# A change to a kernel

A Trainium2 kernel in Tile for eight cores. Each change is traced through the code before it is run; then its result is given, and at the end why.

## The inputs

From the reference program:

~~~python
D_MODEL = 1024
BATCH = 1
SEQ = 256
DEPTH = 4
N_MIXERS = 4
D_FF = 2816
EPS = 1e-6
MASK_VALUE = -1e30
DIL_PATTERNS = ((128, 1), (512, 4), (2048, 16))
N_GROUPS_A = len(DIL_PATTERNS)
HEADS_PER_GROUP = 8
HEAD_DIM_A = 64
ATTN_WIDTH = HEADS_PER_GROUP * HEAD_DIM_A
BAND_BLOCK = 64
CONV_WIDTH = 31
FOURIER_GROUPS = 4
FOURIER_GROUP_DIM = D_MODEL // FOURIER_GROUPS
GLA_HEADS = 4
GLA_DK = D_MODEL // 2
GLA_DV = D_MODEL
GLA_HEAD_K = GLA_DK // GLA_HEADS
GLA_HEAD_V = GLA_DV // GLA_HEADS
GLA_GATE_RANK = 16
GLA_TAU = 16.0
GLA_CHUNK = 64
N_ATTN_LAYERS = (DEPTH + 3) // 4
N_CONV_LAYERS = (DEPTH + 2) // 4
N_FOURIER_LAYERS = (DEPTH + 1) // 4
N_GLA_LAYERS = DEPTH // 4
kernel_name = "hybrid_interleaved_bidir_encoder"
F32 = jnp.float32
_drawn_inputs = setup_float32
def setup_float32(seed: int = 0) -> dict:
    key = jax.random.key(0)
    ks = iter(jax.random.split(key, 32))
    def nrm(shape, fan_in):
        return jax.random.normal(next(ks), shape, F32) * (fan_in ** -0.5)
    def gain(shape):
        return 1.0 + 0.02 * jax.random.normal(next(ks), shape, F32)
    def bias(shape, scale=0.02):
        return scale * jax.random.normal(next(ks), shape, F32)
    D = D_MODEL
    return {
        "x": jax.random.normal(next(ks), (BATCH, SEQ, D), F32),
        "norm_g": gain((DEPTH, 3, D)),
        "final_norm_g": gain((D,)),
        "ffn_w1": nrm((DEPTH, 2, D, D_FF), D),
        "ffn_w3": nrm((DEPTH, 2, D, D_FF), D),
        "ffn_w2": nrm((DEPTH, 2, D_FF, D), D_FF),
        "attn_w_qkv": nrm((N_ATTN_LAYERS, D, N_GROUPS_A * 3 * ATTN_WIDTH), D),
        "attn_w_o": nrm((N_ATTN_LAYERS, ATTN_WIDTH, D), ATTN_WIDTH),
        "conv_w_pw1": nrm((N_CONV_LAYERS, D, 2 * D), D),
        "conv_b_pw1": bias((N_CONV_LAYERS, 2 * D)),
        "conv_w_dw": nrm((N_CONV_LAYERS, CONV_WIDTH, D), CONV_WIDTH),
        "conv_b_dw": bias((N_CONV_LAYERS, D)),
        "conv_ln_g": gain((N_CONV_LAYERS, D)),
        "conv_ln_b": bias((N_CONV_LAYERS, D)),
        "conv_w_pw2": nrm((N_CONV_LAYERS, D, D), D),
        "conv_b_pw2": bias((N_CONV_LAYERS, D)),
        "fnet_w": nrm((N_FOURIER_LAYERS, D, D), D),
        "fnet_b": bias((N_FOURIER_LAYERS, D)),
        "gla_w_in": nrm((N_GLA_LAYERS, D, 2 * GLA_DK + 2 * GLA_DV), D),
        "gla_w_a1": nrm((N_GLA_LAYERS, 2, D, GLA_GATE_RANK), D),
        "gla_w_a2": nrm((N_GLA_LAYERS, 2, GLA_GATE_RANK, GLA_DK), GLA_GATE_RANK),
        "gla_b_a": bias((N_GLA_LAYERS, 2, GLA_DK), 0.1),
        "gla_norm_g": gain((N_GLA_LAYERS, GLA_DV)),
        "gla_w_o": nrm((N_GLA_LAYERS, GLA_DV, D), GLA_DV),
    }
def setup_float32(seed=0):
    import zlib
    import numpy as np
    out = dict(_drawn_inputs(seed))
    spreads = {}
    factors = {'final_norm_g': 2.773,
     'conv_b_pw1': 4.027,
     'conv_ln_g': 4.01,
     'conv_ln_b': 4.43,
     'conv_b_pw2': 2.822,
     'fnet_b': 3.279,
     'gla_b_a': 3.538,
     'gla_norm_g': 8.0}
    for name, (base, spread) in spreads.items():
        noise = np.random.default_rng([zlib.crc32(name.encode()), seed]).standard_normal(out[name].shape)
        drawn = base * np.exp(spread * noise) if base else spread * noise
        out[name] = __import__('jax').numpy.asarray(drawn.astype(out[name].dtype))
    for name, factor in factors.items():
        out[name] = (out[name] * factor).astype(out[name].dtype)
    return out
def setup_inputs():
    return {k: jnp.asarray(v).astype(jnp.bfloat16) for k, v in setup_float32(0).items()}
~~~

## The kernel

This version passes the check below. Parts that the changes do not touch are left out, as marked.

~~~python
import numpy as np
import ml_dtypes
from concourse import mybir
import concourse.bass as bass
BF = mybir.dt.bfloat16
F32 = mybir.dt.float32
U8 = mybir.dt.uint8
ACT = mybir.ActivationFunctionType
ALU = mybir.AluOpType
AX = mybir.AxisListType
GROUPS = [list(range(8))]
EPS = 1e-6
# ... lines 13 to 62 left out
    same = (j // 64) == (i // 64)
    return np.stack([same & (j <= i), same & (j > i)], axis=1).astype(np.uint8)
def kernel(tc, ins, outs):
    nc = tc.nc
    V, S, T, P, SP = nc.vector, nc.scalar, nc.tensor, nc.gpsimd, nc.sync
# ... lines 68 to 79 left out
    ):
        PB = {"up": 3, "y": 2, "m": 3}
        def bk(tag, name=None, dt=F32, n=512):
            return ps.tile([128, n], dt, tag=tag, bufs=PB[tag], name=name or tag)
# ... lines 84 to 86 left out
        def gate(inst, after):
            if after is not None:
                tc.add_manual_dep(
                    inst.ins, after.ins.name,
                    mybir.DependencyInfo(mybir.DependencyClass.Sync, mybir.DependencyReason.DATA),
                    reason="paced load")
        def load(dst, src, after=None):
            i = SP.dma_start(out=dst, in_=src)
            gate(i, after)
            return i
        mms, clock = [], [0.0]
        def MM(o, w, x, start, stop):
            m = T.matmul(o, w, x, start=start, stop=stop, skip_group_check=True)
            clock[0] += x.shape[-1] / 2000.0
            mms.append((clock[0], m))
            return m
# ... lines 103 to 113 left out
        def paced(pieces, lo=0.0, hi=0.95):
            cs = [cost(p[1]) for p in pieces]
            done, k = 0.0, 0
            for p, c in zip(pieces, cs):
# ... lines 118 to 121 left out
                load(p[0], p[1], mms[k][1])
            mms.clear()
            clock[0] = 0.0
        def warm(n):
            w = bk("m", "warm")
            for _ in range(n):
                T.matmul(w[:, 0:128], ones[:], ones[:], start=True, stop=True, skip_group_check=True)
        feed = []
        def drip(n, inst):
            for _ in range(min(n, len(feed))):
                p = feed.pop(0)
                load(p[0], p[1], inst)
        def follow(inst, first):
            tc.add_manual_dep(
                inst.ins, first.ins.name,
                mybir.DependencyInfo(mybir.DependencyClass.NoSync, mybir.DependencyReason.DATA),
                reason="send order")
        def now(pieces):
            for p in pieces:
                load(p[0], p[1])
        ident = wp.tile([128, 128], BF, name="ident")
        ones = wp.tile([128, 128], BF, name="ones")
        V.memset(ones[:], 1.0 / 1024)
        mones = wp.tile([128, 1], BF, name="mones")
        V.memset(mones[:], -1.0 / 1024)
        xs = wp.tile([128, 2, 1024], BF, name="xs", tag="sh1")
# ... lines 148 to 157 stand in the diff
            w1 = fw.tile([128, 8, 352], BF, name="w1")
            w3 = fw.tile([128, 8, 352], BF, name="w3")
            w2 = fw.tile([128, 3, 1024], BF, name="w2")
            s1 = ins["ffn_w1"][l, k].rearrange("(c p) f -> p c f", p=128)
            s3 = ins["ffn_w3"][l, k].rearrange("(c p) f -> p c f", p=128)
            ffw[n] = (w1, w3, w2)
            out = []
            for c in range(0, 8, 2):
                out.append((w1[:, c : c + 2], s1[:, c : c + 2]))
                out.append((w3[:, c : c + 2], s3[:, c : c + 2]))
            for c in range(3):
                r = min(128, 352 - c * 128)
# ... lines 170 to 176 stand in the diff
        load(vec1[0:12, :], ins["norm_g"].rearrange("l k (r p) -> r (l k) p", p=128)[bass.ds(pid, 1)][0])
        load(vec1[12:13, :], ins["final_norm_g"].rearrange("(r p) -> r p", p=128)[bass.ds(pid, 1)])
        vec2 = wp.tile([64, 128], BF, name="vec2")
        VO = {}
        def load_vecs():
            out = []
            r = 0
            def put(nm, n, src):
                nonlocal r
                VO[nm] = r
                out.append((vec2[r : r + n, :], src))
                r += n
            put("wdw", 31, ins["conv_w_dw"][0])
            bp = ins["conv_b_pw1"].rearrange("o (t r p) -> r (o t) p", t=2, p=128)
            put("bpw1", 2, bp[bass.ds(pid, 1)].rearrange("r t p -> (r t) p"))
            put("bdw", 1, ins["conv_b_dw"][:, :])
            put("lng", 1, ins["conv_ln_g"][:, :])
            put("lnb", 1, ins["conv_ln_b"][:, :])
            put("bpw2", 1, ins["conv_b_pw2"][:, :])
            put("fb", 1, ins["fnet_b"][:, :])
            put("ba", 2, ins["gla_b_a"][0])
            put("gn", 1, ins["gla_norm_g"][:, :])
            return out
        dist = wp.tile([128, 6, 256], BF, name="dist", tag="sh2")
        sdiag = wp.tile([128, 6, 128], BF, name="sdiag")
        wqkv = wp.tile([128, 8, 576], BF, name="wqkv", tag="sh3")
        wo = wp.tile([64, 1024], BF, name="wo", tag="sh4")
        def load_attn():
            out = []
            src = ins["attn_w_qkv"][0].rearrange("(c p) (t r d) -> r t p c d", p=128, r=8, d=64)
            order = [0, 3, 1, 4, 6, 7, 2, 5, 8]
            for n, t in enumerate(order):
                out.append((wqkv[:, :, n * 64 : n * 64 + 64], src[bass.ds(pid, 1), t][0]))
            for t in range(2):
                out.append((dist[:, t * 3 : t * 3 + 3, :], c_dist[:, t * 768 : t * 768 + 768].rearrange("p (a b) -> p a b", b=256)))
            out.append((wo[:], ins["attn_w_o"][0]))
# ... lines 213 to 215 left out
        def load_conv():
            out = []
            src = ins["conv_w_pw1"][0].rearrange("(c p) (t r d) -> r t p c d", p=128, r=8, d=128)
            for t in range(2):
                out.append((wpw1[:, :, t * 128 : t * 128 + 128], src[bass.ds(pid, 1), t][0]))
            src = ins["conv_w_pw2"][0].rearrange("(c p) d -> p c d", p=128)
# ... lines 222 to 226 left out
        def load_four():
            out = []
            src = ins["fnet_w"][0].rearrange("(c p) d -> p c d", p=128)
            for c in range(0, 8, 4):
                out.append((wf[:, c : c + 4], src[:, c : c + 4]))
# ... lines 232 to 235 left out
        gw = wp.tile([128, 8, 640], BF, name="gw", tag="sh3")
        ga1 = wp.tile([128, 8, 32], BF, name="ga1")
        ga2 = wp.tile([32, 256], BF, name="ga2")
        gwo = wp.tile([128, 1024], BF, name="gwo", tag="sh4")
        gmask = wp.tile([128, 2, 128], U8, name="gmask")
        def load_gla():
            out = []
            src = ins["gla_w_in"][0].rearrange("(c p) (r d) -> r p c d", p=128, d=128)
            idx = [head, head + 4, head * 2 + 8 + half, head * 2 + 9 - half, pid + 16]
            for n, t in enumerate(idx):
                for c in range(0, 8, 4):
                    out.append((gw[:, c : c + 4, n * 128 : n * 128 + 128], src[bass.ds(t, 1), :, c : c + 4][0]))
            for d in range(2):
                out.append((ga1[:, :, d * 16 : d * 16 + 16], ins["gla_w_a1"][0, d].rearrange("(c p) r -> p c r", p=128)))
                out.append((ga2[d * 16 : d * 16 + 16, d * 128 : d * 128 + 128], ins["gla_w_a2"][0, d]))
            out.append((gwo[:], ins["gla_w_o"][0]))
# ... lines 252 to 255 left out
        ones256 = wp.tile([128, 1], BF, name="ones256")
        V.memset(ones256[:], 1.0 / 256)
        mhalf = wp.tile([128, 2], F32, name="mhalf")
        V.memset(mhalf[:], -0.5)
        identf = wp.tile([128, 128], F32, name="identf")
        V.tensor_copy(identf[:], ident[:])
        HALF = range(2)
# ... lines 263 to 290 stand in the diff
            V.tensor_copy(gown[:, 0, :], pt[:, 0:13])
            V.tensor_scalar(gown[:, 1, :], pt[:, 0:13], 0.5, None, op0=ALU.mult)
            pt = bk("m", "xops", BF, 1024)
            for t in HALF:
                T.transpose(pt[:, t * 128 : t * 128 + 128], xo[:, t, :], ident[:])
            for t in HALF:
                h[t] = ac.tile([128, 128], F32, name=f"h{t}")
                V.tensor_copy(h[t][:], pt[:, t * 128 : t * 128 + 128])
        def own_g(n, half=0):
            return gown[:, half, n : n + 1]
        def rcol(parts):
            rc = ac.tile([128, 1], F32, name="rc", bufs=4)
            V.reduce_sum(rc[:], parts, AX.X)
            P.tensor_tensor(rc[:], rc[:], mhalf[:, 0:1], ALU.pow)
            return rc
        def brow(cols, name="rs", dt=F32):
            n = cols.shape[1]
            bp = bk("m", "bp")
            for i in range(n):
                MM(bp[:, i * 128 : i * 128 + 128], cols[:, i : i + 1].to_broadcast([128, 128]), identf[:], True, True)
# ... lines 311 to 317 stand in the diff
        def slot(part=2):
            if pending:
                for _ in range(part):
                    if next(pending[0], None) is None:
                        pending.clear()
                        break
        def scaled(base, gi):
            hp = ac.tile([128, 128], F32, name="hp", bufs=4)
            V.tensor_scalar(hp[:], base, own_g(gi), None, op0=ALU.mult)
            return hp
        def send_state(cc, t, src, scale, base, hp, gi, sems, dst, sqd):
            hg = ac.tile([128, 128], BF, name="hg", bufs=4)
            V.scalar_tensor_tensor(hg[:], src, own_g(gi, int(scale == 0.5)), hp[:], op0=ALU.mult, op1=ALU.add)
            hn = ac.tile([128, 128], F32, tag=f"h{t}", name=f"h{t}")
# ... lines 332 to 345 stand in the diff
            so = ac.tile([128, 1], F32, name="so", bufs=4)
            V.tensor_scalar(so[:], sp[:, 0:1], EPS / 8.0, None, op0=ALU.add)
            i2 = cc.remote_dma_broadcast_einops(sqd[:], so[:], remote_sem=sems[1], repeat="R p f -> S p (R f)")
            cc.wait_inc(sems[0], i1, acquire=[dst[:]])
            cc.wait_inc(sems[1], i2, acquire=[sqd[:]])
            h[t], hT[t], ssq[t] = hn, dst, sqd
        def out_tiles(t):
            dst = ac.tile([128, 8, 128], BF, tag=f"hT{t}", name=f"hT{t}")
            sqd = ac.tile([128, 8], F32, tag=f"ssq{t}", name=f"ssq{t}")
            return dst, sqd
        def evac(t, ys):
            y = ac.tile([128, 8, 128], BF, tag=f"ys{t}", name=f"ys{t}")
            V.tensor_copy(y[:, 0:4, :], ys[0][:].rearrange("p (c s) -> p c s", c=4))
            S.copy(y[:, 4:8, :], ys[1][:].rearrange("p (c s) -> p c s", c=4))
            return y
        def reduce_send(t, y, scale, gi):
            z = ac.tile([128, 8, 128], BF, tag=f"z{t}", name=f"z{t}")
            dst, sqd = out_tiles(t)
# ... lines 364 to 375 stand in the diff
        def direct_send(t, src, base, hp, gi):
            dst, sqd = out_tiles(t)
            with tc.collective(replica_groups=GROUPS, shared_outs=[dst[:], sqd[:]], sems=2, stream=f"s{t}") as cc:
                yield from send_state(cc, t, src, 1.0, base, hp, gi, cc.sems, dst, sqd)
        def out_mm(w, x):
            ys = [bk("y"), bk("y")]
            for d in range(8):
                MM(ys[d // 4][:, (d % 4) * 128 : (d % 4) * 128 + 128], w[:, d * 128 : d * 128 + 128], x, True, True)
            return ys
        def out_proj(t, ys, scale, gi, w0=14, w1=16):
            y = evac(t, ys)
            if t == 1:
                warm(w0)
                slot(1)
                warm(w1)
                slot()
            start(reduce_send(t, y, scale, gi))
        def ffn(gi, nl):
            w1, w3, w2 = ffw.pop(nl)
            def up_half(t, fi, cs):
                f0, fn = FT[fi]
                for c in cs:
                    MM(ups[fi][:fn, 0:128], w1[:, c, f0 : f0 + fn], hT[t][:, c, :], c == 0, c == 7)
                    MM(ups[fi][:fn, 128:256], w3[:, c, f0 : f0 + fn], hT[t][:, c, :], False, c == 7)
            def scale_up(fi):
                f0, fn = FT[fi]
                tt = ac.tile([128, 2, 128], BF, name="tt", bufs=4)
                V.tensor_tensor(tt[:fn], ups[fi][:fn, 0:256].rearrange("p (a s) -> p a s", a=2),
                                rs[:fn].to_broadcast([fn, 2, 128]), ALU.mult)
                sg = ac.tile([128, 128], BF, name="sg", bufs=4)
                S.activation(sg[:fn], tt[:fn, 0, :], ACT.Silu)
                return tt, sg
            def gate_up(fi, tt, sg):
                fn = FT[fi][1]
                V.tensor_tensor(act[:fn, fi, :], sg[:fn], tt[:fn, 1, :], ALU.mult)
            def down(fi):
                f0, fn = FT[fi]
                for d in range(8):
                    MM(ys[d // 4][:, (d % 4) * 128 : (d % 4) * 128 + 128], w2[:fn, fi, d * 128 : d * 128 + 128], act[:fn, fi, :],
                       fi == 0 and d % 4 == 0, fi == 2)
            for t in HALF:
# ... lines 417 to 428 stand in the diff
                gate_up(1, *s1)
                up_half(t, 2, range(4, 8))
                s2 = scale_up(2)
                ys = [bk("y"), bk("y")]
                down(0)
                slot()
                gate_up(2, *s2)
# ... lines 436 to 446 stand in the diff
                def sreg(t, o):
                    return sps[t][o // 2][:, (o % 2) * 256 : (o % 2) * 256 + 256]
                def put_bias(t):
                    for o, g in enumerate(GO):
                        for q in range(2):
                            MM(sreg(t, o), sdiag[:, g * 2 + q, :], dist[:, t * 3 + g, :], q == 0 and o != 1, False)
                qk = mp.tile([128, 4, 256], BF, name="qk", bufs=1)
                vs = mp.tile([128, 2, 192], BF, name="vs", bufs=1)
                def project(t):
                    put_bias(t)
                    s = slice(t * 128, t * 128 + 128)
                    rc = rcol(ssq[t][:])
                    ab = bk("m", "ab")
                    for c in range(8):
                        for i in range(2):
                            MM(ab[:, i * 128 : i * 128 + 128], wqkv[:, c, i * 128 : i * 128 + 128], hT[t][:, c, :], c == 0 and i == 0, c == 7)
                    cd = bk("m", "cd")
                    if t == 1:
                        for c in range(8):
                            for i in range(2):
                                MM(cd[:64, i * 128 : i * 128 + 128], wqkv[:, c, 256 + i * 64 : 320 + i * 64], hT[t][:, c, :], c == 0 and i == 0, c == 7)
                    rs = brow(rc[:])
                    r = rs[:, 0, :]
                    V.scalar_tensor_tensor(qk[:, 0, s], ab[:, 0:128], 0.125, r, op0=ALU.mult, op1=ALU.mult)
                    V.tensor_tensor(qk[:, 1, s], ab[:, 128:256], r, ALU.mult)
                    if t == 0:
                        slot(1)
                    else:
                        vals(t, rc)
                    if t == 0:
                      for c in range(8):
                        for i in range(2):
                            MM(cd[:64, i * 128 : i * 128 + 128], wqkv[:, c, 256 + i * 64 : 320 + i * 64], hT[t][:, c, :], c == 0 and i == 0, c == 7)
                    V.scalar_tensor_tensor(qk[:64, 2, s], cd[:64, 0:128], 0.125, r[:64], op0=ALU.mult, op1=ALU.mult)
                    V.tensor_tensor(qk[:64, 3, s], cd[:64, 128:256], r[:64], ALU.mult)
                    if t == 0:
                        slot()
                        vals(t, rc)
# ... lines 485 to 497 left out
                mx, pr, sm, dg, pT, tp, op, oT, ys = ([None, None] for _ in range(9))
# ... lines 499 to 504 left out
                for t in HALF:
                    pr[t] = mp.tile([128, 768], BF, name="pr")
                    sm[t] = mp.tile([128, 2], F32, name="smx")
# ... lines 508 to 545 left out
        def prep_vecs():
            pt = bk("m", "vps", BF, 1024)
# ... lines 548 to 561 left out
        def prep_four(units):
            for u in units:
                pt = bk("m", "abp")
# ... lines 565 to 571 left out
        def conv(gi):
            with tc.sbuf_pool(name="mp_conv", bufs=2, reuse_waits="tile") as mp:
                cv, zc, zq, zb, hb, zst, zT, var, ms = ([None, None] for _ in range(9))
                def glu(t):
                    rc = rcol(ssq[t][:])
                    up = bk("up", "cup")
# ... lines 578 to 595 left out
                def stats(t):
                    zst[t] = mp.tile([128, 8, 3], F32, name="zst")
                    with tc.collective(replica_groups=GROUPS, shared_outs=[zst[t][:]], sems=1, stream=f"s{t}") as cc:
# ... lines 599 to 602 left out
                        so = mp.tile([128, 3], F32, name="zso")
                        V.tensor_copy(so[:], st[:, 0:3])
                        i1 = cc.remote_dma_broadcast_einops(zst[t][:], so[:], remote_sem=cc.sems[0], repeat="R p f -> S p R f")
                        cc.wait_inc(cc.sems[0], i1, acquire=[zst[t][:]])
# ... lines 607 to 632 left out
                def gather(t, za):
                    with tc.collective(replica_groups=GROUPS, shared_outs=[zT[t][:]], sems=1, stream=f"s{t}") as cc:
                        i1 = cc.remote_dma_broadcast_einops(zT[t][:], za[:], remote_sem=cc.sems[0], repeat="R p f -> S p R f")
                        cc.wait_inc(cc.sems[0], i1, acquire=[zT[t][:]])
                    return cc.last_trigger
                def project(t):
                    pw = bk("up", "pw")
                    for c in range(8):
                        MM(pw[:, 0:128], wpw2[:, c, :], zT[t][:, c, :], c == 0, c == 7)
                    return direct_send(t, pw[:, 0:128], hb[t][:], hp[t], gi)
# ... lines 643 to 645 left out
                slot(1)
                warm(6)
                cv[0] = bk("y", "cv")
                taps(0, 0, 113, range(16), True)
                slot()
                taps(0, 0, 113, range(16, 31), True)
                glu(1)
                warm(10)
# ... lines 654 to 660 left out
                drip(2, stats(0))
# ... lines 662 to 665 left out
                drip(1, stats(1))
                prep_four(range(3, 4))
                warm(4)
                za = norm(0)
                drip(2, gather(0, za))
                hp[0] = scaled(hb[0][:], gi)
                prep_four(range(4, 6))
                warm(6)
                moments(1)
                center(1)
                warm(8)
# ... lines 677 to 683 stand in the diff
                t1 = gather(1, z1)
                follow(t1, t0)
                drip(2, t1)
# ... lines 687 to 693 stand in the diff
                vs = mp.tile([128, 2, 256], BF, name="fvs", bufs=1)
                hb, hp, rc, fo = ([None, None] for _ in range(4))
                for t in HALF:
                    rc[t] = rcol(ssq[t][:])
                    vp = bk("up", "fv")
                    for c in range(8):
                        MM(vp[:, 0:256], hT[t][:, c, :], wab[:, c, :], c == 0, c == 7)
                    if t == 0:
                        slot(1)
                        warm(14)
                        slot()
                        warm(16)
                    V.tensor_scalar(vs[:, t, :], vp[:, 0:256], rc[t][:], None, op0=ALU.mult)
                    hb[t] = mp.tile([128, 128], F32, name="hb2")
                    V.tensor_scalar(hb[t][:], h[t][:], vc("fb"), None, op0=ALU.add)
                    hp[t] = scaled(hb[t][:], gi)
                warm(10)
                sends = []
                for t in HALF:
                    fo[t] = bk("y", "fo")
                    for k in range(4):
                        st, cs = k // 2, k % 2
# ... lines 716 to 722 stand in the diff
                next(g)
                warm(8)
                pending.append(g)
        msk = wp.tile([128, 128], F32, name="msk")
        msx = wp.tile([128, 130], F32, name="msx")
        for m, c in ((msk, 64), (msx, 65)):
            V.memset(m[:], 1.0)
            V.memset(m[:].rearrange("p (n c) -> p n c", c=c)[:, :, 0:1], 0.0)
        def gla(gi):
            with tc.sbuf_pool(name="mp_gla", bufs=2, reuse_waits="tile") as mp:
                K16, QS = 1.0 / 16.0, 128.0 ** -0.5
                ops, vs, sr, ew, pm, ks, sm4, rc_, r_, lr_, qk_, zp_, rp_, vp_, qp_, sl_, rs_, cx, lx, qi = ([None, None] for _ in range(20))
                def nc4(x):
                    return x.rearrange("p (n c) -> p n c", c=64)
                def project(t):
                    rc = rc_[t]
                    lr = bk("m", "lr")
                    for c in range(8):
                        MM(lr[:32, 0:128], ga1[:, c, :], hT[t][:, c, :], c == 0, c == 7)
                    qp = bk("up", "qkp")
                    def some(cs):
                        for c in cs:
                            for i in range(2):
                                MM(qp[:, i * 128 : i * 128 + 128], gw[:, c, i * 128 : i * 128 + 128], hT[t][:, c, :], c == 0 and i == 0, c == 7)
                    some(range(4))
                    rs = brow(rc[:])
                    some(range(4, 6))
                    if t == 0:
                        slot(1)
                    rs_[t] = rs
                    r_[t] = r = rs[:, 0, :]
                    lrs = mp.tile([32, 128], BF, name="lrs")
                    V.tensor_tensor(lrs[:], lr[:32, 0:128], r[:32], ALU.mult)
                    zp_[t] = zp = bk("m", "zp")
                    for d in HALF:
                        MM(zp[:, d * 128 : d * 128 + 128], ga2[:, d * 128 : d * 128 + 128], lrs[:], True, True)
                    some(range(6, 8))
                    qp_[t] = qp
# ... lines 761 to 768 left out
                def gate(t):
                    rp = bk("up", "grp")
                    for c in range(8):
                        MM(rp[:, 0:128], gw[:, c, 512:640], hT[t][:, c, :], c == 0, c == 7)
                    rp_[t] = mp.tile([128, 128], F32, name="grr")
                    V.tensor_tensor(rp_[t][:], rp[:, 0:128], r_[t], ALU.mult)
# ... lines 775 to 842 left out
                def scores(t):
                    sp = bk("m", "gsp")
                    for d in HALF:
                        MM(sp[:, d * 128 : d * 128 + 128], ops[t][:, 1, d, :], ops[t][:, 0, d, :], True, True)
                    for d in HALF:
                        V.copy_predicated(pm[t][:], gmask[:, d, :], sp[:, d * 128 : d * 128 + 128])
                sb = mp.tile([128, 2, 3, 256], BF, name="gsb", bufs=1)
                us = {}
                def update(d, step):
                    nck = (step, 3 - step)[d]
                    t, r0 = nck // 2, (nck % 2) * 64
                    up = bk(("up", "y")[d], "gup")
                    MM(up[:, 0:256], ks[t][r0 : r0 + 64, d, :], vs[t][r0 : r0 + 64, :], True, True)
                    li = (nck % 2) * 64 + (63, 0)[d]
                    dst = sb[:, d, 0, :]
                    if step:
                        us[d, step] = mp.tile([128, 256], F32, name=f"gust{d}{step}", bufs=1)
                        dst = us[d, step][:]
                    S.activation(dst, up[:, 0:256], ACT.Copy, scale=ew[t][:, 0, d, li : li + 1])
                def state(d, step):
                    nck = (step, 3 - step)[d]
                    V.scalar_tensor_tensor(sb[:, d, step, :], sb[:, d, step - 1, :], sm4[nck // 2][:, d, nck % 2, 1:2], us[d, step][:], op0=ALU.mult, op1=ALU.add)
                def across(t):
                    qi[t] = mp.tile([128, 2, 2, 64], BF, name="gqi")
                    for d, nl in (((0, 1), (1, 0), (1, 1)), ((0, 0), (0, 1), (1, 0)))[t]:
                        V.tensor_scalar(qi[t][:, d, nl, :], ops[t][:, 0, d, nl * 64 : nl * 64 + 64], sm4[t][:, d, nl, 0:1], None, op0=ALU.mult)
                def values_out(t):
                    vs[t] = mp.tile([128, 256], BF, name="gvs")
                    S.activation(vs[t][:], vp_[t][:, 0:256], ACT.Copy, scale=rc_[t][:])
                S.preload_act_table_set("natural_log_exp_and_others")
                rc_[0] = rcol(ssq[0][:])
                gns = mp.tile([128, 1], F32, name="gns", bufs=1)
                V.tensor_scalar(gns[:], vc("gn"), QS, None, op0=ALU.mult)
                for t in HALF:
                    cx[t] = mp.tile([128, 2, 65], F32, name="gcx")
                    lx[t] = mp.tile([128, 2, 65], F32, name="glx")
                    V.memset(lx[t][:, :, 0:1], 0.0)
                    pm[t] = mp.tile([128, 128], BF, name="gpm")
# ... lines 881 to 899 stand in the diff
                queries(1)
                vp_[1] = values(1)
                keys(0)
                next(g0)
                d1 = decay(1, diffs(1, *l1))
                next(d1)
                next(d1)
                gate(1)
# ... lines 908 to 936 stand in the diff
                    op[t] = bk("up", "gop")
                    for hf in range(2):
                        MM(op[t][:, hf * 128 : hf * 128 + 128], vs[t][:, hf * 128 : hf * 128 + 128], pm[t][:], True, False)
                        mm = []
                        for nck in (2 * t, 2 * t + 1):
                            if nck > 0:
                                mm.append((0, nck - 1, nck % 2))
                            if nck < 3:
                                mm.append((1, 2 - nck, nck % 2))
                        for i, (d, step, nl) in enumerate(mm):
                            MM(op[t][:, hf * 128 + nl * 64 : hf * 128 + nl * 64 + 64], sb[:, d, step, hf * 128 : hf * 128 + 128],
                               qi[t][:, d, nl, :], False, i == len(mm) - 1 or mm[i + 1][2] != nl)
# ... lines 949 to 965 stand in the diff
                    MM(rb[:, 0:128], sob[:, t : t + 1].to_broadcast([128, 128]), identf[:], True, True)
                    og[t] = mp.tile([128, 128], BF, name="gog")
                    V.tensor_tensor(og[t][:], sr[t][:], rb[:, 0:128], ALU.mult)
# ... lines 969 to 975 stand in the diff
        paced(load_ffn(1) + load_vecs() + load_ffn(2)[:4], 0.0, 0.8)
        prep_vecs()
        ffn(3, 1)
        paced(ld[2][4:] + load_conv() + load_four()[:2])
        ffn(4, 2)
        paced(four[2:] + load_ffn(3)[:2])
        feed.extend(ld[3][2:] + load_ffn(4)[:4])
# ... lines 983 to 986 left out
        paced(feed + ld[4][2:] + load_ffn(5)[:4], 0.1)
        ffn(7, 4)
        paced(ld[5][4:] + load_ffn(6)[:4])
        feed.clear()
        feed.extend(ld[6][4:])
# ... lines 992 to 995 left out
        paced(feed + load_gla()[:4], 0.1)
        feed.clear()
        ffn(10, 6)
        paced(lg_[4:], 0.0)
        feed.extend(load_ffn(7))
# ... lines 1001 to 1010 stand in the diff
~~~

## The check

Each version is built for the chip and then run in the instruction-level simulator with its race detector on. The run must end, and the outputs must be finite and agree with the reference within bounds. A version can fail by a data race, a semaphore race, a deadlock, NaN or inf, wrong values, a read of memory that it has not written, or a refusal by the build. The simulator fills memory that was never written with NaN and refuses most reads of bytes that still belong to an earlier tile. Tile gives a tile its slot at its first write; tiles of one tag take their slots in the order in which the code first writes them, while other ready work may be reordered; a deadlock over slots is found when the kernel is built.

## Change 1, to the kernel above

~~~diff
--- before.py
+++ after.py
@@ -148,10 +148,10 @@
         vec0 = wp.tile([8, 128], BF, name="vec0")
         vec1 = wp.tile([16, 128], BF, name="vec1")
         xo = wp.tile([128, 2, 128], BF, name="xo")
+        load(xs[:, 0, :], ins["x"][0, 0:128, :])
+        S.dma_start(out=vec0[:], in_=ins["norm_g"][0, 0].rearrange("(c p) -> c p", p=128))
         S.dma_start(out=ident[:], in_=c_id[:, :])
-        S.dma_start(out=vec0[:], in_=ins["norm_g"][0, 0].rearrange("(c p) -> c p", p=128))
-        for t in range(2):
-            load(xs[:, t, :], ins["x"][0, t * 128 : t * 128 + 128, :])
+        S.preload_act_table_set("silu_and_others")
         ffw, ld, lg_, four = {}, {}, [], []
         def load_ffn(n):
             l, k = n // 2, n % 2
@@ -170,7 +170,9 @@
                 out.append((w2[:r, c, :], ins["ffn_w2"][l, k, c * 128 : c * 128 + r]))
             ld[n] = out
             return out
-        now(load_ffn(0))
+        now(load_ffn(0)[:8])
+        load(xs[:, 1, :], ins["x"][0, 128:256, :])
+        now(ld[0][8:])
         load(xo[:], ins["x"][0].rearrange("(t p) (r d) -> r p t d", p=128, d=128)[bass.ds(pid, 1)][0])
         slope = wp.tile([128, 6], F32, name="slope")
         load(slope[:], c_slope.rearrange("r p n -> r p n")[bass.ds(pid, 1)][0])
@@ -263,28 +265,23 @@
         gcol = wp.tile([128, 8], F32, name="gcol")
         gown = wp.tile([128, 2, 13], F32, name="gown")
         hT, ssq, h = [None, None], [None, None], [None, None]
-        def initial():
-            warm(34)
-            pt = bk("m", "gps", BF, 1024)
-            T.transpose(pt[:, 0:8], vec0[:], ident[0:8, 0:8])
-            V.tensor_copy(gcol[:], pt[:, 0:8])
-            for t in HALF:
-                hT[t] = ac.tile([128, 8, 128], BF, tag=f"hT{t}", name=f"hT{t}")
-                for c4 in range(2):
-                    pt = bk(("up", "y")[t], "xps", BF, 1024)
-                    for cc in range(4):
-                        c = c4 * 4 + cc
-                        T.transpose(pt[:, cc * 128 : cc * 128 + 128], xs[:, t, c * 128 : c * 128 + 128], ident[:])
-                    for cc in range(4):
-                        c = c4 * 4 + cc
-                        if t == 0 and cc % 2:
-                            S.activation(hT[t][:, c, :], pt[:, cc * 128 : cc * 128 + 128], ACT.Copy, scale=gcol[:, c : c + 1])
-                        else:
-                            V.tensor_scalar(hT[t][:, c, :], pt[:, cc * 128 : cc * 128 + 128], gcol[:, c : c + 1], None, op0=ALU.mult)
-                xq = ac.tile([128, 1024], BF, name="xq", bufs=1)
-                ssq[t] = ac.tile([128, 8], F32, tag=f"ssq{t}", name=f"ssq{t}")
-                V.memset(ssq[t][:], EPS / 7.0)
-                S.activation(xq[:], xs[:, t, :], ACT.Square, scale=1.0 / 32.0, accum_out=ssq[t][:, 0:1])
+        def initial(t):
+            hT[t] = ac.tile([128, 8, 128], BF, tag=f"hT{t}", name=f"hT{t}")
+            xq = ac.tile([128, 1024], BF, name="xq", bufs=1)
+            ssq[t] = ac.tile([128, 8], F32, tag=f"ssq{t}", name=f"ssq{t}")
+            V.memset(ssq[t][:], EPS / 7.0)
+            S.activation(xq[:], xs[:, t, :], ACT.Square, scale=1.0 / 32.0, accum_out=ssq[t][:, 0:1])
+            pts = [bk(("y", "up")[t], "xps", BF, 1024) for _ in range(2)]
+            for c in range(8):
+                T.transpose(pts[c // 4][:, (c % 4) * 128 : (c % 4) * 128 + 128], xs[:, t, c * 128 : c * 128 + 128], ident[:])
+            if t == 0:
+                pt = bk("m", "gps", BF, 1024)
+                T.transpose(pt[:, 0:8], vec0[:], ident[0:8, 0:8])
+                V.tensor_copy(gcol[:], pt[:, 0:8])
+            for cc in range(4):
+                V.tensor_scalar(hT[t][:, cc, :], pts[0][:, cc * 128 : cc * 128 + 128], gcol[:, cc : cc + 1], None, op0=ALU.mult)
+                c = cc + 4
+                S.activation(hT[t][:, c, :], pts[1][:, cc * 128 : cc * 128 + 128], ACT.Copy, scale=gcol[:, c : c + 1])
         def own_state():
             pt = bk("m", "ops", BF, 1024)
             T.transpose(pt[:, 0:13], vec1[0:13, :], ident[0:13, 0:13])
@@ -311,7 +308,7 @@
             rs = ac.tile([128, n, 128], dt, name=name)
             S.copy(rs[:], bp[:, 0 : n * 128].rearrange("p (n s) -> p n s", n=n))
             return rs
-        pending, fillers, last_send = [], [], [None]
+        pending, fillers, sent = [], [], [None]
         def fill(n):
             for _ in range(min(n, len(fillers))):
                 fillers.pop(0)()
@@ -332,14 +329,8 @@
             V.scalar_tensor_tensor(hn[:], src, scale, base, op0=ALU.mult, op1=ALU.add)
             sq = ac.tile([128, 128], BF, name="sq", bufs=4)
             S.activation(sq[:], hn[:], ACT.Square)
-            src = hg
-            if gi == 12:
-                fp = bk("m", "fp", BF, 1024)
-                T.transpose(fp[:, 0:128], hg[:], ident[:])
-                src = ac.tile([128, 128], BF, name="hgT")
-                V.tensor_copy(src[:], fp[:, 0:128])
-            i1 = cc.remote_dma_broadcast_einops(dst[:], src[:], remote_sem=sems[0], repeat="R p f -> S p R f")
-            last_send[0] = cc.last_trigger
+            i1 = cc.remote_dma_broadcast_einops(dst[:], hg[:], remote_sem=sems[0], repeat="R p f -> S p R f")
+            sent[0] = cc.last_trigger
             yield 2
             sp = bk("m", "ss")
             MM(sp[:, 0:1], sq[:], ones[:, 0:1], True, True)
@@ -364,12 +355,43 @@
             with tc.collective(replica_groups=GROUPS, shared_outs=[z[:], dst[:], sqd[:]], sems=3, stream=f"s{t}") as cc:
                 inc = cc.remote_dma_broadcast_einops(z[:], y[:], remote_sem=cc.sems[0], rearrange="R p S f -> S p R f")
                 cc.wait_inc(cc.sems[0], inc, acquire=[z[:]])
+                if gi == 12:
+                    yield from last_send(cc, t, z, dst, sqd)
+                    return
                 hp = scaled(h[t][:], gi)
                 yield 1
                 sm = bk("m", "sm")
                 for r in range(8):
                     MM(sm[:, 0:128], ident[:], z[:, r, :], r == 0, r == 7)
                 yield from send_state(cc, t, sm[:, 0:128], scale, h[t][:], hp, gi, cc.sems[1:3], dst, sqd)
+        def last_send(cc, t, z, dst, sqd):
+            pt = bk("m", "hps")
+            MM(pt[:, 0:128], h[t][:], identf[:], True, True)
+            hr = ac.tile([128, 128], F32, name="hr")
+            S.copy(hr[:], pt[:, 0:128])
+            yield 1
+            sm = bk("m", "sm")
+            for r in range(8):
+                MM(sm[:, 0:128], z[:, r, :], ident[:], r == 0, r == 7)
+            hn = ac.tile([128, 128], F32, name="hnr")
+            V.scalar_tensor_tensor(hn[:], sm[:, 0:128], 0.5, hr[:], op0=ALU.mult, op1=ALU.add)
+            hg = ac.tile([128, 128], BF, name="hgr")
+            V.tensor_tensor(hg[:], hn[:], grow[:], ALU.mult)
+            sq = ac.tile([128, 128], BF, name="sq", bufs=4)
+            so = ac.tile([128, 1], F32, name="so", bufs=4)
+            S.activation(sq[:], hn[:], ACT.Square, scale=1.0 / 32.0, accum_out=so[:])
+            i1 = cc.remote_dma_broadcast_einops(dst[:], hg[:], remote_sem=cc.sems[1], repeat="R p f -> S p R f")
+            yield 2
+            V.tensor_scalar(so[:], so[:], EPS / 8.0, None, op0=ALU.add)
+            i2 = cc.remote_dma_broadcast_einops(sqd[:], so[:], remote_sem=cc.sems[2], repeat="R p f -> S p (R f)")
+            cc.wait_inc(cc.sems[1], i1, acquire=[dst[:]])
+            cc.wait_inc(cc.sems[2], i2, acquire=[sqd[:]])
+            hT[t], ssq[t] = dst, sqd
+        grow = wp.tile([128, 128], F32, name="grow")
+        def final_row():
+            pt = bk("m", "gps2")
+            MM(pt[:, 0:128], gown[:, 0, 12:13].to_broadcast([128, 128]), identf[:], True, True)
+            S.copy(grow[:], pt[:, 0:128])
         def start(gen):
             next(gen)
             pending.append(gen)
@@ -417,12 +439,15 @@
                 act = ac.tile([128, 3, 128], BF, name="act")
                 rc = rcol(ssq[t][:])
                 ups = [bk("up") for _ in range(3)]
-                up_half(t, 0, range(8))
-                up_half(t, 1, range(8))
+                if nl == 0 and t == 0:
+                    for c in range(8):
+                        up_half(t, 0, [c])
+                        up_half(t, 1, [c])
+                else:
+                    up_half(t, 0, range(8))
+                    up_half(t, 1, range(8))
                 rs = brow(rc[:])
                 s0, s1 = scale_up(0), scale_up(1)
-                if nl == 0 and t == 0:
-                    own_state()
                 up_half(t, 2, range(4))
                 slot(1)
                 gate_up(0, *s0)
@@ -436,11 +461,15 @@
                 fill(8)
                 down(1)
                 down(2)
+                if nl == 0 and t == 0:
+                    initial(1)
                 y = evac(t, ys)
+                if nl == 0 and t == 0:
+                    own_state()
+                start(reduce_send(t, y, 0.5, gi))
                 if nl == 0 and t == 0:
                     for q in range(6):
                         V.tensor_scalar(sdiag[:, q, :], ident[:], slope[:, q : q + 1], None, op0=ALU.mult)
-                start(reduce_send(t, y, 0.5, gi))
         def attention(gi):
             with tc.sbuf_pool(name="mp_attn", bufs=2, reuse_waits="tile") as mp:
                 sps = [[bk("up", "s00"), bk("up", "s01")], [bk("y", "s10"), bk("y", "s11")]]
@@ -677,7 +706,7 @@
                 prep_four(range(6, 8))
                 s0 = project(0)
                 next(s0)
-                t0 = last_send[0]
+                t0 = sent[0]
                 z1 = norm(1)
                 hp[1] = scaled(hb[1][:], gi)
                 next(s0, None)
@@ -687,7 +716,7 @@
                 warm(14)
                 s1 = project(1)
                 next(s1)
-                drip(2, last_send[0])
+                drip(2, sent[0])
                 pending.append(s1)
         def fourier(gi):
             with tc.sbuf_pool(name="mp_four", bufs=2, reuse_waits="tile") as mp:
@@ -716,7 +745,7 @@
                         MM(fo[t][:, 0:128], vs[:, st, cs * 128 : cs * 128 + 128], dft[:, 2 * cs, st, t * 128 : t * 128 + 128], k == 0, k == 3)
                 g = direct_send(0, fo[0][:, 0:128], hb[0][:], hp[0], gi)
                 next(g)
-                drip(1, last_send[0])
+                drip(1, sent[0])
                 warm(8)
                 next(g, None)
                 g = direct_send(1, fo[1][:, 0:128], hb[1][:], hp[1], gi)
@@ -881,19 +910,18 @@
                     V.memset(pm[t][:], 0.0)
                 project(0)
                 l0 = logs(0)
+                slot()
                 vp_[0] = values(0)
-                slot()
                 queries(0)
-                gate(0)
                 values_out(0)
                 g0, g1 = gate_act(0), gate_act(1)
                 lg0 = diffs(0, *l0)
-                warm(10)
                 rc_[1] = rcol(ssq[1][:])
                 d0 = decay(0, lg0)
                 next(d0)
+                project(1)
                 next(d0)
-                project(1)
+                gate(0)
                 next(d0)
                 l1 = logs(1)
                 next(d0)
@@ -908,29 +936,29 @@
                 next(d1)
                 next(d0)
                 scores(0)
-                warm(16)
+                warm(18)
                 values_out(1)
                 next(g0)
                 next(d1)
                 keys(1)
-                update(0, 0)
                 next(d1)
+                scores(1)
                 update(1, 0)
                 update(1, 1)
                 across(0)
+                across(1)
+                next(g0)
                 warm(4)
                 update(1, 2)
                 state(1, 1)
-                scores(1)
+                update(0, 0)
                 update(0, 1)
                 state(1, 2)
                 update(0, 2)
-                next(g0)
                 state(0, 1)
                 next(g1)
-                across(1)
                 state(0, 2)
-                next(g1)
+                final_row()
                 warm(10)
                 op, ro, og = [None, None], [None, None], [None, None]
                 def outputs(t):
@@ -949,17 +977,21 @@
                 outputs(0)
                 outputs(1)
                 so = bk("m", "gso")
+                o2 = [mp.tile([128, 2, 128], BF, name="go2") for _ in HALF]
                 for t in HALF:
-                    o2 = mp.tile([128, 2, 128], BF, name="go2")
-                    S.activation(o2[:], op[t][:, 0:256].rearrange("p (a s) -> p a s", a=2), ACT.Square)
+                    S.activation(o2[t][:], op[t][:, 0:256].rearrange("p (a s) -> p a s", a=2), ACT.Square)
+                warm(5)
+                for t in HALF:
                     for hf in range(2):
-                        MM(so[:, t : t + 1], o2[:, hf, :], ones256[:], hf == 0, hf == 1)
+                        MM(so[:, t : t + 1], o2[t][:, hf, :], ones256[:], hf == 0, hf == 1)
+                next(g1)
                 sob = mp.tile([128, 2], F32, name="gsob")
                 V.tensor_scalar(sob[:], so[:, 0:2], QS * QS, EPS, op0=ALU.mult, op1=ALU.add)
                 P.tensor_tensor(sob[:], sob[:], mhalf[:], ALU.pow)
                 next(g1)
                 for t in HALF:
                     V.tensor_tensor(sr[t][:], op[t][:, 0:128], sr[t][:], ALU.mult)
+                warm(3)
                 warm(8)
                 for t in HALF:
                     rb = bk("m", "grb")
@@ -969,7 +1001,8 @@
                 out_proj(0, out_mm(gwo, og[0][:]), 1.0, gi)
                 out_proj(1, out_mm(gwo, og[1][:]), 1.0, gi, 4, 14)
                 S.preload_act_table_set("silu_and_others")
-        initial()
+        warm(24)
+        initial(0)
         ffn(1, 0)
         paced(load_attn(), 0.0, 0.85)
         attention(2)
@@ -1001,10 +1034,12 @@
         gla(11)
         assert not feed
         ffn(12, 7)
+        warm(20)
+        slot(1)
         slot()
         fo = ac.tile([128, 2, 8, 128], BF, name="fo", bufs=1)
         for t in HALF:
             rc = rcol(ssq[t][:])
-            V.tensor_scalar(fo[:, t, 0:4, :], hT[t][:, 0:4, :], rc[:], None, op0=ALU.mult)
-            S.activation(fo[:, t, 4:8, :], hT[t][:, 4:8, :], ACT.Copy, scale=rc[:])
+            V.tensor_scalar(fo[:, t, 0:6, :], hT[t][:, 0:6, :], rc[:], None, op0=ALU.mult)
+            S.activation(fo[:, t, 6:8, :], hT[t][:, 6:8, :], ACT.Copy, scale=rc[:])
             SP.dma_start(out=out[0, t * 128 : t * 128 + 128, :], in_=fo[:, t].rearrange("p r d -> p (r d)"))
~~~

### Trace

1. Hunks in order.
 - Loads: `xs[:, 0]` goes first, `vec0` before `ident`, a silu table preload is added, and `xs[:, 1]` goes between `ld[0][:8]` and `ld[0][8:]`.
 - `initial(t)` is split per half; tags "y"/"up"/"m", `gcol`, `hT`, `ssq`, `xq`.
 - The list `last_send` is renamed `sent`.
 - `send_state` loses its `gi == 12` transpose.
 - `reduce_send` branches to a new `last_send`; new tiles `hr`, `hnr`, `hgr`, `grow`; new `final_row`.
 - `ffn`: interleaved chunks for the first half; `initial(1)`, `own_state()` and the `sdiag` fill move.
 - conv and fourier: only the rename.
 - gla: `slot`, `gate(0)`, `project(1)`, `scores(1)`, `across(1)`, `update(0, 0)` and the g0/g1 steps move; `o2` becomes a list; warms change.
 - Tail: `warm(24)`, `initial(0)`, `warm(20)`, `slot(1)`, and a 6/2 split of `fo`.

2. Do the split loads cover every piece? `load_ffn(0)` appends 4×2 = 8 pieces of w1/w3, then 3 of w2. `[:8]` and `ld[0][8:]` take 8 + 3 = 11, and `ld[0]` is set before the slice is taken. Both `xs` halves are loaded.

3. `initial(0)`: `pts` takes both "y" banks. c = 0..3 write `pts[0]`, c = 4..7 `pts[1]`, each 4×128 BF columns = 1 KiB of a 2 KiB bank. `gcol` is copied from "gps" before the first `V.tensor_scalar`. VectorE reads `pts[0]` and ScalarE `pts[1]`, so the engines read different banks. All eight c of `hT[0]` are written: cc and cc + 4. `ssq[0]` gets EPS/7 in all columns and column 0 is then replaced by the accumulator, giving sum + EPS in total, as before.

4. Is `initial(1)` early enough, and are its banks free? It runs inside `ffn(1, 0)`, t = 0, after `down(2)`. Its two "up" banks come from `ups`, whose readers are the `scale_up` calls, all traced earlier; the "y" banks held by `ys` are not asked for. `hT[1]` and `ssq[1]` are first read at t = 1. `gcol` exists from t = 0. Nothing closes a cycle.

5. Who writes `gown` and `h[0]` before their first read? `start(reduce_send(...))` calls `scaled(h[t][:], gi)`. `own_state()` now stands directly above that `start`, after `evac`, so both are written. `sdiag` is read only in `attention(2)`, after the moved fill.

6. Interleaved `up_half(t, 0, [c])`, `up_half(t, 1, [c])`: c = 0 starts with True at columns 0:128, then False at 128:256 onto cleared bits; c = 3 adds; c = 7 stops. `ups[0]` and `ups[1]` are different banks, so one start does not clear the other's group.

7. `last_send` values. `MM(pt, h[t], identf)` gives h transposed, [token, d]. `z[:, r, :]` as stationary and `ident` as moving gives sum over r of z[r] transposed, also [token, d]; r = 0 starts and r = 7 stops. `hn = 0.5*sm + hr`, with `ffn` passing 0.5. `final_row`: `gown[:, 0, 12:13]` broadcast against `identf` gives g[n] in every row, so `grow` multiplies along d. The old path scaled per partition d and then transposed: equal apart from rounding. One PSUM input per VectorE instruction holds.

8. Squares: `S.activation(sq, hn, Square, scale=1/32, accum_out=so)` sums hn²/1024 per token; the old form was `sq` against `ones` = 1/1024. Both give [128, 1] by token, then EPS/8 is added, and 8 ranks give EPS. Could `so` be read unwritten? The accumulator output writes it; `initial` with EPS/7 in only seven surviving columns relies on the same overwriting. The in-place add follows as a tracked dependency.

9. Semaphores and generator steps. z uses `sems[0]`, dst `sems[1]`, sqd `sems[2]`: one send and one wait each, as the slice `cc.sems[1:3]` had. `return` after `yield from` leaves the `with` normally. `start` stops at `yield 1`. For t = 0 the next `slot(1)` reaches `yield 2` and `slot()` ends it. For t = 1 the tail's `slot(1)` reaches `yield 2`; `slot()` gets None and clears. `hT[1]` and `ssq[1]` are set before the output loop.

10. Is `grow` written before `last_send` reads it? `final_row()` runs in `gla(11)`, and `ffn(12, 7)` comes later. Its bank "gps2" in "m" is drained by `S.copy`.

11. Rename: every printed `last_send[0]` became `sent[0]`, set in `send_state`; the conv and fourier users go through `send_state`. Left-out lines cannot be checked.

12. gla, first part. `slot(1)` in `project(0)` plus `slot()` complete the pending send before `rc_[1] = rcol(ssq[1][:])`. `gate(0)` needs `r_[0]`, written in `project(0)`, but `project(1)` now makes a second `rs` first. That is two live `rs` tiles; the buffer count of `ac` lies in left-out lines. No printed line shows a count of one. In "up", the new order qp0, qp1, grp0 holds at most three with grp0 drained at once by `rp_`; `queries` and `keys` bodies are left out. `gate(0)` still precedes the first `next(g0)`.

13. gla, second part. Step counts: g0 is advanced 3 times before and after, and g1 3 times; d0 and d1 keep their counts. `scores(1)` follows the last `next(d1)`, so `ops[1]` is as complete as it was. `update(1, 0)` (nck 3, t 1) and `update(1, 1)` (nck 2) precede `state(1, 1)`; `update(1, 2)` precedes `state(1, 2)`; `update(0, 0)` and `update(0, 1)` precede `state(0, 1)`; `update(0, 2)` precedes `state(0, 2)`. `across(1)` reads `ops[1]` and `sm4[1]`, the decay products. The third `next(g1)` still precedes the use of `sr[1]`.

14. `o2`: two "go2" tiles in a pool with bufs=2, both live at once, which fits. In `so`, t = 0 finishes both hf before t = 1 starts; that start clears bits and leaves column 0's data.

15. Output: [token, R, d], with 0:6 on VectorE and 6:8 on ScalarE, covers 8 blocks. Space: `grow` adds 512 B; `hr`, `hnr` and `hgr` add 1280 B per buffer and `hgT` frees 256 B. The total cannot be formed from the printed lines.

16. No fault was met. The riskiest new access is `last_send`'s read of `grow` and the accumulated `so`, closed by `final_row()` in `gla(11)` and by `accum_out=so[:]`. What remains open is the `rs` buffer count and the SBUF total. The forecast is a pass.

Verdict before the run: it passes the check (chance of passing: 83 in 100).

### Result

The version passed the check.

## Why change 1 passed

A near version deadlocked:

~~~text
concourse.bass_interp.DeadlockException: Deadlock detected!
Tile xps_335 (needed by I-337, InstMatmult from kernel.py::276) is waiting for a slot of tag 'y' of pool 'ps' (bufs=2); all of that tag's slots are held by y_303, y_304.
If the tiles on a line above must be live at the same time, raise bufs= for their tag or give some of them another tag.
Core 0, ins I-338, InstMatmult from kernel.py::276 deadlocked waiting for instruction I-337, InstMatmult from kernel.py::276 to start in instruction I-338
Core 0, ins I-339, InstMatmult from kernel.py::276 deadlocked waiting for instruction I-338, InstMatmult from kernel.py::276 to start in instruction I-339
[cut]
~~~

From that version to this one:

~~~diff
--- before.py
+++ after.py
@@ -272,5 +272,5 @@
             V.memset(ssq[t][:], EPS / 7.0)
             S.activation(xq[:], xs[:, t, :], ACT.Square, scale=1.0 / 32.0, accum_out=ssq[t][:, 0:1])
-            pts = [bk("y", "xps", BF, 1024) for _ in range(2)]
+            pts = [bk(("y", "up")[t], "xps", BF, 1024) for _ in range(2)]
             for c in range(8):
                 T.transpose(pts[c // 4][:, (c % 4) * 128 : (c % 4) * 128 + 128], xs[:, t, c * 128 : c * 128 + 128], ident[:])
~~~

The likeliest break is where `initial(1)` was moved: in `ffn(1, 0)`, first half, after `down(2)` and before `y = evac(t, ys)`. There `ys = [bk("y"), bk("y")]` holds both slots of tag "y" (`"y": 2`), and the last readers of those two tiles are the `evac` copies, written after `initial(1)`.

The line that keeps it right is `pts = [bk(("y", "up")[t], "xps", BF, 1024) for _ in range(2)]`. For t = 1 it takes two of the three "up" slots. Their previous tiles, `ups`, were last read by the `scale_up` calls written earlier, so they can be freed without `evac`. For t = 0 it takes "y" before any `ys` exists, and its own readers come before the first `down`.

The near version had `bk("y", ...)` for both halves. Its message says so: `xps_335` waits for a slot of tag 'y' (bufs=2), "held by y_303, y_304". Those are the two `ys` tiles of the first half: `bk` names a tile after its tag when no name is given, and no other unnamed "y" tile is written before `initial(1)`. The transposes of `initial(1)` then wait for `evac`. Likely `evac` in turn waits behind the `hT[1]` copies of `initial(1)`, written before it for VectorE and ScalarE; that part of the message is cut.

The rule, a tag has only `bufs` slots and a tile waits until one is freed, comes from the code's `PB` and the message. The near version gives no program, so nothing of it reaches a chip.

The trace in hindsight. The forecast was right. Step 4 decided it: it asked whether the banks of `initial(1)` are free, found the "up" readers in `scale_up`, and noted that the "y" banks held by `ys` are not asked for, which is the near version's fault. Step 16 still named `last_send`'s read of `grow` and `so` as the riskiest access, not the slots of step 4.

Steps 11, 12 and 15 rested partly on left-out lines: other uses of the old name, the buffer count of `rs`, and the SBUF total. The pass settles these for the build and the simulator; a chip run is not run.

To carry over. When a block that allocates PSUM tiles moves into the middle of another phase, count which tiles of each tag are still unread there, and take the new ones from a tag whose last readers are already written above.
